# A change to a kernel

A Trainium2 kernel in raw Bass. Each change is traced through the code before it is run; then its result is given, and at the end why.

## The inputs

From the reference program:

~~~python
D_MODEL = 1024
BATCH = 1
SEQ = 1024
DEPTH = 1
GRID_W = 64
CTX_LEN = 256
N_BRANCH = 4
CONF_D = 512
CONF_K = 31
SSD_D = 768
SSD_HEADS = 12
SSD_HEAD_DIM = 64
SSD_GROUPS = 4
SSD_HPG = SSD_HEADS // SSD_GROUPS
SSD_STATE = 128
SSD_CONV_K = 3
SSD_CHUNK = 128
SSD_BC = SSD_GROUPS * SSD_STATE
SSD_XBC = SSD_D + 2 * SSD_BC
SSD_PROJ = SSD_D + SSD_XBC + 2 * SSD_HEADS
HY_D = 512
HY_ORDER = 2
HY_SHORT_K = 3
HY_EMB = 33
HY_BANDS = (HY_EMB - 1) // 2
HY_HID = 64
HY_N_FILT = HY_ORDER * 2 * HY_D
HY_MIN_DECAY = math.log(1e-2) / 1.5
HY_MAX_DECAY = math.log(1e-2) / 0.3
SC_D = 512
SC_K = 3
OFF_A = 0
OFF_B = OFF_A + 2 * CONF_D
OFF_C = OFF_B + SSD_PROJ
OFF_D = OFF_C + 3 * HY_D
OFF_G = OFF_D + 3 * SC_D
PROJ_TOTAL = OFF_G + N_BRANCH * D_MODEL
MOE_GROUPS = 4
MOE_EPG = 8
MOE_EXPERTS = MOE_GROUPS * MOE_EPG
MOE_TOP_K = 2
MOE_FF = 512
MOE_BLOCK = 128
DN_ALPHA = (2 * DEPTH) ** 0.25
DN_BETA = (8 * DEPTH) ** -0.25
LN_EPS = 1e-5
F32 = jnp.float32
~~~

The reference program's inputs, by name, type and shape:

~~~text
x: float32 [1, 1024, 1024]
c: float32 [1, 1024]
ctx: float32 [1, 256, 1024]
c_ctx: float32 [1024]
w_mod: float32 [1, 1024, 6144]
b_mod: float32 [1, 6144]
ln_g: float32 [1, 2, 1024]
ln_b: float32 [1, 2, 1024]
w_in: float32 [1, 1024, 10776]
conf_dw_w: float32 [1, 31, 512]
conf_dw_b: float32 [1, 512]
conf_ln_g: float32 [1, 512]
conf_ln_b: float32 [1, 512]
ssd_conv_w: float32 [1, 3, 1792]
ssd_conv_b: float32 [1, 1792]
ssd_a_log: float32 [1, 2, 12]
ssd_dt_bias: float32 [1, 2, 12]
ssd_d: float32 [1, 12]
ssd_norm_g: float32 [1, 768]
hy_short_w: float32 [1, 3, 1536]
hy_short_b: float32 [1, 1536]
hy_w1: float32 [1, 33, 64]
hy_b1: float32 [1, 64]
hy_w2: float32 [1, 64, 64]
hy_b2: float32 [1, 64]
hy_freq: float32 [1, 2, 64]
hy_w3: float32 [1, 64, 2048]
hy_bias: float32 [1, 2, 512]
sc_conv_w: float32 [1, 3, 512]
w_branch_a: float32 [1, 512, 1024]
w_branch_b: float32 [1, 768, 1024]
w_branch_c: float32 [1, 512, 1024]
w_branch_d: float32 [1, 512, 1024]
w_out: float32 [1, 1024, 1024]
rt_group_w: float32 [1, 1024, 4]
rt_group_b: float32 [1, 4]
rt_expert_w: float32 [1, 1024, 32]
rt_expert_b: float32 [1, 32]
ex_w_gate: float32 [1, 32, 1024, 512]
ex_w_up: float32 [1, 32, 1024, 512]
ex_w_down: float32 [1, 32, 512, 1024]
~~~

## The kernel

This version passes the check below. Parts that the changes do not touch are left out, as marked.

~~~python
import math
from dataclasses import dataclass
from contextlib import ExitStack, contextmanager
import numpy as np
import concourse.bass as bass
from concourse import mybir
F32 = mybir.dt.float32
F32R = mybir.dt.float32r
I32 = mybir.dt.int32
ALU = mybir.AluOpType
ACT = mybir.ActivationFunctionType
AX = mybir.AxisListType
# ... lines 13 to 29 left out
HY_D = 512
# ... lines 31 to 43 left out
RADIX = 4
# ... lines 45 to 48 left out
HALF_C = HY_D // CH_HALVES
# ... lines 50 to 66 left out
    for step in CONV_STEPS:
# ... lines 68 to 148 left out
    for step in CONV_STEPS:
# ... lines 150 to 165 left out
    def step(self, ins):
        ins.then_inc(self.sem, 1)
        self.steps += 1
        return ins
# ... lines 170 to 173 left out
        before, steps = self.start, self.steps
# ... lines 175 to 183 left out
class Ring:
# ... lines 185 to 205 left out
    def stream(self, sp):
# ... lines 207 to 209 left out
        if n == 0:
            sp.sem_inc(self.freed, RING)
# ... lines 212 to 221 left out
        if count % RING:
            for slot in range(RING):
                if slot < count % RING:
                    self.load(sp, base + turn * RING + slot, slot, source(turn, slot))
                else:
                    sp.wait_ge(self.freed, base + turn * RING + slot + 1)
                    sp.sem_inc(self.landed[slot], 16)
# ... lines 229 to 236 left out
class Kernel:
# ... lines 238 to 288 left out
    def split(self, v, ch, x, upper, rest, ready):
        ch.step(self.nc.vector.tensor_copy(upper, x))
        ch.wait()
        self.nc.vector.tensor_tensor(rest, x, upper.bitcast(F32), ALU.subtract).then_inc(ready, 1)
# ... lines 293 to 297 left out
def stage_front(k, q_tok, scratch, base_at):
# ... lines 299 to 308 left out
    with k.stage("front") as (sb, sem):
# ... lines 310 to 312 left out
        even, odd = at("even", 0, [P, TT, 2, HY_D]), at("odd", 32, [P, TT, 2, HY_D])
# ... lines 314 to 371 left out
        with nc.Block() as block:
# ... lines 373 to 392 left out
            def _(pe):
# ... lines 394 to 417 left out
                def block_sum(n, bank, slot, first, of):
                    kt, comp, o = units[n]
                    for i, t in enumerate(of):
                        mm = nc.tensor.matmul(ps[:, 4 * (n % 2) + bank, :],
                                              ring.buf[:, slot, (first + i) * P:(first + i + 1) * P],
                                              (even, odd)[comp][:, t, o, :], start=(i == 0), stop=(i == len(of) - 1))
# ... lines 424 to 618 left out
            def _(v):
# ... lines 620 to 623 left out
                for layer, (b, f) in enumerate((("hy_b1", "hy_f1"), ("hy_b2", "hy_f2"))):
# ... lines 625 to 630 left out
                    ch.step(nc.vector.tensor_scalar(whole[:, :], whole[:, :], ROUND, None, ALU.subtract))
# ... lines 632 to 644 left out
                for n, (t, o) in enumerate(halves):
# ... lines 646 to 659 left out
                    else:
                        v.sem_inc(filt_ready, 1)
                    for dst, op in ((even, ALU.add), (odd, ALU.subtract)):
# ... lines 663 to 676 left out
                tt(even[0:1, 0, :, :], even[0:1, 0, :, :], bias[:, :, :], ALU.add).then_inc(bias_added, 1)
                for n in range(len(units)):
                    b = n % 2
                    v.wait_ge(second_ready, n + 1)
                    for q, op in enumerate((ALU.add, ALU.subtract)):
# ... lines 682 to 686 left out
                    tt(spec[:, b, 2:4, :], pair[:, :, :], ps[:, 4 * b:4 * b + 2, :], ALU.subtract).then_inc(spec_ready, 1)
                    v.wait_ge(spec_ready, 2 * n + 2)
                    v.sem_inc(sums_read, 1)
                    for kt in split_at(n):
                        v.wait_ge(u_cast, kt + 1)
                        tt(k.uT_rest[:, kt, :], k.uT[:, kt, :], k.uT_upper[:, kt, :].bitcast(F32),
                           ALU.subtract).then_inc(u_split, 1)
# ... lines 694 to 771 left out
def split_weights(k, act, v, base, m, upper, cast, w_split):
# ... lines 773 to 779 left out
    if v is not None:
        v.wait_ge(cast, m + 1)
        nc.vector.tensor_tensor(ring.rest[:, slot, :], ring.buf[:, slot, :],
                                upper[:, m % upper.shape[1], :].bitcast(F32), ALU.subtract).then_inc(w_split, 1)
# ... lines 784 to 800 left out
def stage_ssd(k, dt, scratch):
# ... lines 802 to 818 left out
    with k.stage("ssd") as (sb, sem):
# ... lines 820 to 831 left out
        step, log_decay, log_step, to_end, cum = (
            at_byte(x, small_at + 2112 + 960 * q, [P, n_all, 2, HEADS])
            for q, x in enumerate(("step", "log_decay", "log_step", "to_end", "cum")))
# ... lines 835 to 940 left out
        with nc.Block() as block:
# ... lines 942 to 1128 left out
            def _(act):
# ... lines 1130 to 1164 left out
                for m in range(1, items):
# ... lines 1166 to 1191 left out
                    else:
# ... lines 1193 to 1195 left out
                        act.sem_inc(lined, 1)
# ... lines 1197 to 1222 left out
            def _(v):
# ... lines 1224 to 1229 left out
                tt(uc_rest[:, :, :], uc[:, :, :], uc_upper[:, :, :].bitcast(F32), ALU.subtract).then_inc(uc_split, 1)
# ... lines 1231 to 1311 left out
                for m in range(1, items):
# ... lines 1313 to 1320 left out
                    if m == 1:
# ... lines 1322 to 1325 left out
                        tt(heads(to_end), chunks_of(total_at), heads(cum), ALU.subtract).then_inc(cum_read, 1)
                        v.wait_ge(log_step_ready, 1)
                        ch.step(tt(heads(dt["bias"]), heads(log_step), heads(cum), ALU.subtract))
                    if m == turning + 2:
# ... lines 1330 to 1333 left out
                        tt(cum_lo[:, :, :], turned_cum, cum_up[:, :, :].bitcast(F32), ALU.subtract).then_inc(cum_split, 1)
                    if m == 3:
# ... lines 1336 to 1339 left out
                        v.sem_inc(dt_ready, 1)
                v.sem_inc(state_done, 1)
# ... lines 1342 to 1583 left out
        ch = chain[0]
# ... lines 1585 to 1598 left out
        ch = chain[0]
# ... lines 1600 to 1734 left out
def stage_long_conv(k, q_tok, q_rest, y_cT, work, work_rest):
# ... lines 1736 to 1743 left out
    with k.stage("lc") as (sb, sem):
# ... lines 1745 to 1748 left out
        fold, freq = sb("fold", [P, RADIX, 2, HALF_C]), sb("freq", [P, RADIX, 2, HALF_C])
        cross, upper = sb("cross", [P, RADIX, HALF_C]), sb("upper", [P, 2, 2, HALF_C])
        spec_in, spec_free = [sem("spec_in0"), sem("spec_in1")], sem("spec_free")
        upper_ready, front_read, wave_ready, z_ready = (sem(x) for x in ("upper_ready", "front_read", "wave_ready", "z_ready"))
# ... lines 1753 to 1771 left out
        with nc.Block() as block:
# ... lines 1773 to 1794 left out
            def _(pe):
# ... lines 1796 to 1815 left out
                def back(o, h, kt):
                    part = o * CH_HALVES + h
                    pe.wait_ge(wave_ready, unit(o, h, kt) + 1)
# ... lines 1819 to 1822 left out
                        slot = item % RING
                        ring.arrived(pe, item - slot, 0, slot)
                        for i, r in enumerate(pair):
                            for mt in range(PER_R):
                                for comp in range(2):
                                    at = (i * PER_R + mt) * 2 + comp
                                    mm = nc.tensor.matmul(ps[:, 4 + r, half(mt)], ring.buf[:, slot, at * P:(at + 1) * P],
                                                          wave[:, h, kt, r, comp, :], start=(kt == mt == comp == 0),
                                                          stop=(kt == KTILES - 1 and mt == PER_R - 1 and comp == 1))
                        mm.then_inc(ring.freed, 1)
                def gate_half(g, h):
                    n = 2 * g + h
                    if h == 0:
                        slot = gate_at[g] % RING
                        ring.arrived(pe, gate_at[g] - slot, 0, slot)
                        pe.wait_ge(gate_split, g + 1)
                    pe.wait_ge(front_read, n + 1)
                    upper, rest = homes[g]
                    lo, hi = HALVES[h]
                    for kt in range(KT):
                        parts = ((upper, k.uT_upper), (upper, k.uT_rest), (rest, k.uT_upper))
                        for i, (weight, x) in enumerate(parts):
                            mm = nc.tensor.matmul(ps[:, GATE_BANK, :], weight[:, kt, :], x[:, kt, lo:hi],
                                                  start=(kt == 0 and i == 0), stop=(kt == KT - 1 and i == 2))
                            if h == 0 and kt == 0 and i == 0:
                                mm.then_inc(ring.freed, 1)
                    mm.then_inc(gate_mm, 1)
                def turn(m):
                    if m == 0:
                        pe.wait_ge(gate_read, 2 * KEPT)
                    pe.wait_ge(z_ready, RADIX * (PARTS - CH_HALVES + m // 2 + 1))
                    if m < 2:
                        pe.wait_ge(front_read, UNITS)
                    else:
                        pe.wait_ge(out_ready, m - 1)
                    for t in range(TT):
                        mm = nc.tensor.transpose(ps[:, 2 * (m % 2) + t // 4, (t % 4) * P:(t % 4 + 1) * P],
                                                 q_tok[:, t, m * P:(m + 1) * P], k.const("ident"))
                    mm.then_inc(turned, 1)
                for way, *which in CONV_STEPS[:-1]:
                    {FRONT: front, BACK: back, GATE: gate_half}[way](*which)
                turn(0)
                turn(1)
                back(1, B, 1)
                turn(2)
                turn(3)
                pe.wait_ge(w_dt_in, 16)
                step_rows(k, range(KT // 4))
            @block.scalar
            def _(act):
                def cast_gate(g):
                    slot = gate_at[g] % RING
                    ring.arrived(act, gate_at[g] - slot, 0, slot)
                    if g == 1:
                        act.wait_ge(gate_mm, 2)
                    elif g >= 2:
                        act.wait_ge(z_ready, RADIX * (g - 1))
                    nc.scalar.copy(homes[g][0], ring.buf[:, slot, :].rearrange("p (k m) -> p k m", k=KT)
                                   ).then_inc(gate_cast, 1)
                cast_gate(0)
                for u in range(UNITS):
                    act.wait_ge(ring.freed, ring.done(front_at[u]))
                    if u:
                        act.wait_ge(front_read, u)
                    nc.scalar.copy(upper[:, :, :, :].rearrange("p r c n -> p r (c n)"), ps[:, 2:4, :]).then_inc(upper_ready, 1)
                    if u % 2 == 0 and u:
                        cast_gate(u // 2)
                    act.wait_ge(gate_mm, u + 1)
                    if u:
                        act.wait_ge(gate_out, 16 * u)
                    nc.scalar.activation(staged[:, :], ps[:, GATE_BANK, :], ACT.Sigmoid).then_inc(gate_read, 1)
                for m in range(HY_D // P - 1):
                    act.wait_ge(turned, m + 1)
                    if m == 0:
                        act.wait_ge(spec_free, UNITS)
                    nc.scalar.copy(*channels(m)).then_inc(out_ready, 1)
            @block.vector
            def _(v):
                ch = Chain(v, dve)
                tt = nc.vector.tensor_tensor
# ... lines 1903 to 1908 stand in the diff
                    upper, rest = homes[g]
                    tt(rest, ring.buf[:, slot, :].rearrange("p (k m) -> p k m", k=KT), upper.bitcast(F32),
                       ALU.subtract).then_inc(gate_split, 1)
                def spectrum(o, h, kt):
                    u = unit(o, h, kt)
                    left, lag = spec[:, u % 2, 0, :, :], spec[:, u % 2, 1, :, :]
                    low = ps[:, 0:2, :].rearrange("p r (c n) -> p r c n", c=2)
                    v.wait_ge(upper_ready, u + 1)
                    v.wait_ge(ring.freed, ring.done(front_at[u] + 1))
                    ch.step(tt(fold[:, 0:2, :, :], low, upper[:, :, :, :], ALU.add))
                    ch.step(tt(fold[:, 2:4, :, :], low, upper[:, :, :, :], ALU.subtract))
                    ch.wait()
                    v.sem_inc(front_read, 1)
# ... lines 1922 to 1931 stand in the diff
                               left.unsqueeze(2).broadcast_to([P, RADIX, 2, HALF_C]), ALU.mult))
                    ch.step(tt(cross[:, :, :], freq[:, :, 1, :], lag, ALU.mult))
                    ch.wait()
                    ch.step(tt(fold[:, :, 0, :], fold[:, :, 0, :], cross[:, :, :], ALU.subtract))
                    ch.wait()
                    tt(cross[:, :, :], freq[:, :, 0, :], lag, ALU.mult).then_inc(spec_free, 1)
                    v.wait_ge(spec_free, u + 1)
                    ch.step(tt(fold[:, :, 1, :], fold[:, :, 1, :], cross[:, :, :], ALU.add))
                    ch.wait()
                    ch.step(tt(freq[:, 0:2, :, :], fold[:, 0:2, :, :], fold[:, 2:4, :, :], ALU.add))
                    ch.step(tt(freq[:, 2:4, :, :], fold[:, 0:2, :, :], fold[:, 2:4, :, :], ALU.subtract))
                    ch.wait()
                    if o:
                        v.wait_ge(ring.freed, ring.done(back_at[unit(0, h, kt)] + 1))
                    if (o, h, kt) == (0, B, 1):
# ... lines 1947 to 1956 stand in the diff
                    for r in range(RADIX):
                        tiles = slice(r * PER_R, (r + 1) * PER_R)
                        v.wait_ge(ring.freed, ring.done(back_at[unit(o, h, KTILES - 1)] + r // 2))
                        at = (o + 1) * HY_D + h * HALF_C
                        tt(q_tok[:, tiles, half(h)], ps[:, 4 + r, :].rearrange("p (t n) -> p t n", n=HALF_C),
                           q_tok[:, tiles, at:at + HALF_C], ALU.mult).then_inc(z_ready, 1)
                rest_gate(0)
                spectrum(0, A, 0)
                spectrum(0, A, 1)
                spectrum(0, B, 0)
                gate(0, A)
                spectrum(0, B, 1)
                spectrum(1, A, 0)
                gate(0, B)
                spectrum(1, A, 1)
                spectrum(1, B, 0)
                gate(1, A)
                spectrum(1, B, 1)
                gate(1, B)
                v.wait_ge(z_ready, RADIX * PARTS)
                v.wait_ge(turned, HY_D // P)
                nc.vector.tensor_copy(*channels(HY_D // P - 1)).then_inc(last_ready, 1)
                v.wait_ge(last_ready, 1)
def conformer_part(k, sem, upper, y_aT, y_dT, room):
    nc, ring, ps = k.nc, k.ring, k.ps
    tiles = CONF_D // P
    rows = T // GRID_W
    centre = CONF_K // 2
    conf_items, items = 2 * tiles, 5 * tiles
    base = ring.claim(conf_items)
    ring.claim(3 * tiles)
    sig, val, cg, line, conv = (room[x] for x in ("sig", "val", "cg", "line", "conv"))
    cast, w_split, sig_ready, val_ready, dve = (sem(x) for x in (
        "cast", "w_split", "sig_ready", "val_ready", "dve"))
    conf_ready, added, sum_mm, centred = sem("conf_ready"), sem("added"), sem("sum_mm"), sem("centred")
    squared, squares_added, squares_mm = sem("squared"), sem("squares_added"), sem("squares_mm")
    var_ready, root, scaled, silu_done = sem("var_ready"), sem("root"), sem("scaled"), sem("silu_done")
    cg_ready, xv_read, bg_read = sem("cg_ready"), sem("xv_read"), sem("bg_read")
    total, rstd = sig[:, 0, :], sig[:, 1, :]
    squares = val
    def banks(b):
        return ps[:, b:b + 2, :].rearrange("p b n -> p (b n)")
    def done(m):
        return ring.done(base + m)
    def tensor_program(pe, free):
        def project(m, bank):
            pe.wait_ge(w_split, m + 1)
            for h, cols in enumerate(HALVES):
                mm = k.split_product(m % RING, upper, k.uT_rest, k.uT_upper, ps[:, bank + h, :], cols)
            mm.then_inc(ring.freed, 1)
        def short(i, parts=(0, 1, 2)):
            for part in parts:
                if i:
                    pe.wait_ge((cg_ready, xv_read, bg_read)[part], i)
                project(conf_items + 3 * i + part, 2 * part)
        def channel_sum(src, done):
            for h, (lo, hi) in enumerate(HALVES):
                mm = nc.tensor.matmul(ps[:, 6 + h, :], k.ones[:, :], src[:, lo:hi], start=True, stop=True)
            mm.then_inc(done, 1)
        for t in range(tiles):
            for part in range(2):
                if t < 2:
                    free(pe, 2 * t + part)
                elif part == 0:
                    pe.wait_ge(val_ready, t - 1)
                project(2 * t + part, 4 * (t % 2) + 2 * part)
        pe.wait_ge(val_ready, tiles - 1)
        short(0, (0, 1))
        pe.wait_ge(val_ready, tiles)
        short(0, (2,))
        short(1)
        short(2, (0,))
        pe.wait_ge(added, tiles - 1)
        channel_sum(total, sum_mm)
        short(2, (1, 2))
        short(3, (0,))
        pe.wait_ge(squares_added, tiles - 1)
        channel_sum(squares[:, 0, :], squares_mm)
        short(3, (1, 2))
    def scalar_program(act):
# ... lines 2037 to 2074 left out
    def vector_program(v, ahead):
        ch = Chain(v, dve)
        tt = nc.vector.tensor_tensor
# ... lines 2078 to 2164 left out
        for t in range(tiles):
            tt(y_aT[:, t, :], y_aT[:, t, :], total, ALU.subtract).then_inc(centred, 1)
# ... lines 2167 to 2196 left out
class LayerNorm:
# ... lines 2198 to 2204 left out
    def vector(self, v, ch, s, n, out, last_sem):
# ... lines 2206 to 2213 left out
        ch.step(stt(out=s, in0=s, scalar=self.mv[:, 0:1], in1=self.g, op0=ALU.subtract, op1=ALU.mult))
# ... lines 2215 to 2218 left out
    def modulated(self, v, ch, s, n, u, u_g, u_b, u_sem, out, last_sem):
# ... lines 2220 to 2227 left out
        ch.step(stt(out=u, in0=s, scalar=self.mv[:, 0:1], in1=u_g, op0=ALU.subtract, op1=ALU.mult))
# ... lines 2229 to 2232 left out
        ch.step(stt(out=s, in0=s, scalar=self.mv[:, 0:1], in1=self.g, op0=ALU.subtract, op1=ALU.mult))
# ... lines 2234 to 2256 left out
def stage_experts(k, rows, weights, plan, merged, merged_rest, early_in):
# ... lines 2258 to 2264 left out
    with k.stage("ex") as (sb, sem):
# ... lines 2266 to 2300 left out
        own, miss, cand, before, top = (rt[n] for n in ("own", "miss", "cand", "before", "top"))
# ... lines 2302 to 2310 left out
        which, every, count, over, extra, shift = (rt[n] for n in (
            "which", "every", "count", "over", "extra", "shift"))
# ... lines 2313 to 2376 left out
        with nc.Block() as block:
# ... lines 2378 to 2458 left out
            def _(pe):
# ... lines 2460 to 2511 left out
                    return nc.tensor.matmul(where, k.const("before"), chosen[:, lo:hi, :].rearrange("p t e -> p (t e)"),
                                            start=False, stop=True)
# ... lines 2514 to 2524 left out
                pe.sem_inc(x_mm, 1)
                pe.sem_inc(used, AHEAD)
# ... lines 2527 to 2592 left out
            def _(act):
# ... lines 2594 to 2649 left out
                def body(i, b, j):
# ... lines 2651 to 2653 left out
                    if first:
                        act.sem_inc(y_ready, 1)
# ... lines 2656 to 2686 left out
            def _(v):
                ch = Chain(v, dve)
                def rest_w_out(kt):
                    v.wait_ge(w_cast, kt + 1)
                    nc.vector.tensor_tensor(w_lo[:, kt, :], w_out[:, kt, :], w_up[:, kt, :].bitcast(F32),
                                            ALU.subtract).then_inc(w_split, 1)
                def rest_merged(t):
                    v.wait_ge(m_cast, t + 1)
                    cols = slice(t * P, (t + 1) * P)
                    nc.vector.tensor_tensor(merged_rest[:, :, cols], merged[:, :, cols], m_up[:, t % RING, :, :].bitcast(F32),
                                            ALU.subtract).then_inc(m_split, 1)
# ... lines 2698 to 2714 left out
                def rest_chunk(i, b, m):
                    v.wait_ge(cast, i * CH + (m + 1))
                    nc.vector.tensor_tensor(chunk(rest, m, b), chunk(raw, m, b), slot(m, b).bitcast(F32),
                                            ALU.subtract).then_inc(whole, 1)
# ... lines 2719 to 2793 left out
                tt(which, best[:, 1, :], best[:, 0, :], ALU.subtract).then_inc(d_ready, 1)
                tt(g_exp, logits[:, :, 0:G], wide(top, G), ALU.subtract).then_inc(g_exp_in, 1)
# ... lines 2796 to 2805 left out
                ch.step(tt(shift, shift, iota[:, 0:E], ALU.subtract))
# ... lines 2807 to 2839 left out
                do(stt(out=ids_f[:, :], in0=ps[:, 7, 0:SLOTS], scalar=1.0, in1=none[:, :], op0=ALU.subtract, op1=ALU.add))
# ... lines 2841 to 2865 left out
                def body(i, b, j):
                    v.wait_ge(x_cast, i + 1)
                    nc.vector.tensor_tensor(x_lo, ps[:, 2:4, :].rearrange("p b (k n) -> p (b k) n", n=P),
                                            x_up.bitcast(F32), ALU.subtract).then_inc(x_ready, 1)
# ... lines 2870 to 2874 left out
                    for h, bank in enumerate((0, 4)):
                        v.wait_ge(hid_cast, i * 2 + (h + 1))
                        part = slice(2 * h, 2 * h + 2)
                        nc.vector.tensor_tensor(hid_lo[:, part, :], ps[:, bank, 0:QF].rearrange("p (f n) -> p f n", n=P),
                                                hid_up[:, part, :].bitcast(F32), ALU.subtract).then_inc(hidc_ready, 1)
# ... lines 2880 to 2928 left out
    for step, at in STEP_AT.items():
# ... lines 2930 to 2977 left out
~~~

## The check

Each version is built for the chip and then run in the instruction-level simulator with its race detector on. The run must end, and the outputs must be finite and agree with the reference within bounds. A version can fail by a data race, a semaphore race, a deadlock, NaN or inf, wrong values, a read of memory that it has not written, or a refusal by the build. The simulator fills memory that was never written with NaN and refuses most reads of bytes that still belong to an earlier tile.

## Change 1, to the kernel above

~~~diff
--- before.py
+++ after.py
@@ -1903,6 +1903,10 @@
                 def butterfly(out, both):
                     ch.step(tt(out[:, 0, :, :], both[:, 0, :, :], both[:, 1, :, :], ALU.add))
                     ch.step(tt(out[:, 2, :, :], both[:, 0, :, :], both[:, 1, :, :], ALU.subtract))
+                def turned_pair(out, even, odd, near, far):
+                    spots = out[:, :, :, :].rearrange("p r c n -> p (r c) n")
+                    ch.step(tt(spots[:, 2:8:5, :], even, odd[:, ::-1, :], near))
+                    return tt(spots[:, 3:7:3, :], even[:, ::-1, :], odd, far)
                 def rest_gate(g):
                     slot = gate_at[g] % RING
                     v.wait_ge(gate_cast, g + 1)
@@ -1922,10 +1926,7 @@
                     if u % 2 == 0 and u:
                         rest_gate(u // 2)
                     butterfly(freq, fold[:, 0:2, :, :])
-                    ch.step(tt(freq[:, 1, 0, :], fold[:, 2, 0, :], fold[:, 3, 1, :], ALU.subtract))
-                    ch.step(tt(freq[:, 1, 1, :], fold[:, 2, 1, :], fold[:, 3, 0, :], ALU.add))
-                    ch.step(tt(freq[:, 3, 0, :], fold[:, 2, 0, :], fold[:, 3, 1, :], ALU.add))
-                    ch.step(tt(freq[:, 3, 1, :], fold[:, 2, 1, :], fold[:, 3, 0, :], ALU.subtract))
+                    ch.step(turned_pair(freq, fold[:, 2, :, :], fold[:, 3, :, :], ALU.subtract, ALU.add))
                     ch.wait()
                     v.wait_ge(spec_in[u % 2], 16 * (u // 2 + 1))
                     ch.step(tt(fold[:, :, :, :], freq[:, :, :, :],
@@ -1947,10 +1948,7 @@
                         v.wait_ge(gate_mm, 4)
                     out = wave[:, h, kt, :, :, :]
                     butterfly(out, freq[:, 0:2, :, :])
-                    ch.step(tt(out[:, 1, 0, :], freq[:, 2, 0, :], freq[:, 3, 1, :], ALU.add))
-                    ch.step(tt(out[:, 1, 1, :], freq[:, 2, 1, :], freq[:, 3, 0, :], ALU.subtract))
-                    ch.step(tt(out[:, 3, 0, :], freq[:, 2, 0, :], freq[:, 3, 1, :], ALU.subtract))
-                    tt(out[:, 3, 1, :], freq[:, 2, 1, :], freq[:, 3, 0, :], ALU.add).then_inc(wave_ready, 1)
+                    turned_pair(out, freq[:, 2, :, :], freq[:, 3, :, :], ALU.add, ALU.subtract).then_inc(wave_ready, 1)
                     ch.wait()
                     v.wait_ge(wave_ready, u + 1)
                 def gate(o, h):
~~~

### Trace

1. The hunks, in order.
 - Hunk 1 adds `turned_pair(out, even, odd, near, far)`. It views `out` as [P, 8, n] and issues two `tensor_tensor` instructions, one on spots `2:8:5` and one on spots `3:7:3`. The first is counted on `dve` through `ch.step`; the second is returned.
 - Hunk 2, in `spectrum`, replaces four counted writes of `freq[:, 1, ...]` and `freq[:, 3, ...]` by one `turned_pair` call wrapped in `ch.step`. It touches `fold`, `freq` and `dve`.
 - Hunk 3 replaces four writes into `wave[:, h, kt, 1, ...]` and `wave[:, h, kt, 3, ...]`, three counted on `dve` and one on `wave_ready`, by a `turned_pair` call whose second instruction increments `wave_ready`. It touches `freq`, `wave`, `dve` and `wave_ready`.

2. Indices of the view. `freq` is [P, 4, 2, 256], since `HALF_C` is 512 // 2. In `"p r c n -> p (r c) n"`, spot = 2r + c; the strides are 512 for r and 256 for c, so the merge is one dimension with step 256 and count 8. `2:8:5` gives spots 2 and 7, as 12 is past the end. `3:7:3` gives spots 3 and 6, as 9 is past the stop. Each has two rows, as `even` and `odd` do. Spot 2 is (1,0), 7 is (3,1), 3 is (1,1) and 6 is (3,0): the four places the removed lines wrote, each once, none out of bounds.

3. Arithmetic of the forward call, near = subtract and far = add. With e = `fold[:, 2]` and o = `fold[:, 3]`, the reversed `odd` gives rows o1, o0.
 - Spot 2 = e0 - o1; the removed line for (1,0) has `fold[:, 2, 0, :]` minus `fold[:, 3, 1, :]`, the same.
 - Spot 7 = e1 - o0; the removed (3,1) is the same.
 - The second instruction reverses `even`. Spot 3 = e1 + o0, matching (1,1). Spot 6 = e0 + o1, matching (3,0).

4. Arithmetic of the inverse call, near = add and far = subtract, with e = `freq[:, 2]` and o = `freq[:, 3]`.
 - Spot 2 = e0 + o1, as the removed (1,0).
 - Spot 7 = e1 + o0, as the removed (3,1), an add.
 - Spot 3 = e1 - o0, as the removed (1,1).
 - Spot 6 = e0 - o1, as the removed (3,0).
 Operand order in both subtractions is kept, so no sign changes.

5. Does the view of `wave` hold? `out = wave[:, h, kt, :, :, :]`, and the PE reads `wave[:, h, kt, r, comp, :]`, so the last three dims are r, comp and n. The declaration of `wave` is left out. If those dims are dense, as the merge needs, the spots are right; nothing printed shows padding between r and c.

6. Are the operands legal for VectorE? Each operand is a partition dim plus a two-row dim and a 256-element run: three dims. Output steps between rows are 5 x 256 = 1280 and 3 x 256 = 768 elements; the input steps are +256 or -256. The innermost run has step 1. Nothing steps over partitions in a later dim, which is what the Trainium skill's SBUF page forbids. All operands use the same partitions, so the two SBUF inputs start in one quadrant. The reversed read starts at row 1 and ends at row 0 of its own slice. The Trainium skill describes even unit step -1 for the vector engine's modes and lists a backwards VectorE read among its SBUF measurements. How the builder turns `::-1` into a pattern is not printed; numpy-like slicing is the stated form, and the pattern of [step, count] can hold it.

7. Order in the forward half. `fold[:, 2:4]` is written by a `ch.step`, then `ch.wait()` precedes `front_read`, so `turned_pair` reads landed data. `butterfly(freq, ...)` writes spots 0, 1, 4 and 5; the pair writes {2, 7} and {3, 6}. No byte is shared, although the spans interleave. Could an interleaved span count as a conflict? By bytes it does not, and the race check is described over accesses to the same memory. Next comes `ch.wait()`, before `tt(fold[:, :, :, :], freq[:, :, :, :], ...)` reads all of `freq` and overwrites `fold`.

8. Are both instructions inside that wait? The first is counted by the inner `ch.step`, the second by the outer one, because `turned_pair` returns the instruction. Each goes through `step` once: `then_inc(self.sem, 1)` and `self.steps += 1`. The chain thus counts butterfly 2 + pair 2 = 4 where it counted 2 + 4 = 6. Increments and the expected count fall together, since both come from `step`. No printed line of another engine waits on `dve` in this stage; the body of `Chain.wait` is left out, but `steps` is its count.

9. Order in the inverse half. `freq[:, 0:2]` and `freq[:, 2:4]` are written by counted steps, then `ch.wait()`. After it come the waits on `ring.freed` when `o` is 1, and on `gate_mm` 4 for (0, B, 1); both lie outside the changed lines and still precede every write of `wave`. So reuse of `wave[:, h, kt]` by part o = 1 stays behind the PE's reads of o = 0.

10. `wave_ready`. The returned instruction takes one increment per unit. Unit 0: 0 to 1; the vector side waits 1 and `back` waits `unit + 1` = 1. A middle unit u = 4 goes to 5 and waits 5. The last, u = UNITS - 1, reaches UNITS. The first pair instruction increments only `dve`, so no instruction carries a second increment.

11. Does `wave_ready` cover spots 2 and 7 for the PE? The increment sits on the later instruction, for {3, 6}. Before the change the same increment likewise covered butterfly's writes and three counted writes issued earlier on the queue. The Trainium skill's tensor page calls the VectorE queue strict FIFO, and its VectorE page says the next op starts after the eight-slice pipe empties except when not held; the reliance is of the same kind, with one instruction instead of three between butterfly and the signal. The `dve` count is waited by `ch.wait()` on the vector side itself, followed by `v.wait_ge(wave_ready, u + 1)`, so the next unit's writes to `fold` and `freq` follow completed reads.

12. Names and space. `turned_pair` differs from the semaphore `turned`; its `even` and `odd` are parameters; `ch` and `tt` are defined above it. No buffer, bank or semaphore is added. The removed lines held no waits.

13. Weighing. Spots, signs, counts and signals all agree with the replaced code. The riskiest access is the reversed read `odd[:, ::-1, :]` paired with the stepped write `spots[:, 2:8:5, :]`; its values close on step 3 and step 4, and its order closes on the `ch.wait()` after it and on `wave_ready`. The remaining doubt is whether the builder accepts a negative slice step, which no printed line denies. The forecast is that the version passes.

Verdict before the run: it passes the check (chance of passing: 85 in 100).

### Result

The version passed the check.

## Why change 1 passed

A near version failed with a data race:

~~~text
RaceCondition: Single-core race (core 0)
READ(sb_merged) without proper synchronization with prior op WRITE(sb_merged) which is DVE instruction #178, but this READ is only synchronized with DVE instructions through #177.
Prior Instruction I-2865 : DVE TensorTensor wait:S[lc_dve]>=12 out=[dt.float32@sb_merged_set:[[8192, 128], [1, 512]]] in=[dt.float32@lc_freq_set:[[2048, 128], [1, 512]], dt.float32@lc_freq_set+512:[[2048, 128], [1, 512]]] op=AluOpType.add  update:S[lc_dve]++1
[cut]
~~~

From that version to this one:

~~~diff
--- before.py
+++ after.py
@@ -1907,5 +1907,5 @@
                     spots = out[:, :, :, :].rearrange("p r c n -> p (r c) n")
                     ch.step(tt(spots[:, 2:8:5, :], even, odd[:, ::-1, :], near))
-                    ch.step(tt(spots[:, 3:7:3, :], even[:, ::-1, :], odd, far))
+                    return tt(spots[:, 3:7:3, :], even[:, ::-1, :], odd, far)
                 def rest_gate(g):
                     slot = gate_at[g] % RING
@@ -1927,5 +1927,5 @@
                         rest_gate(u // 2)
                     butterfly(freq, fold[:, 0:2, :, :])
-                    turned_pair(freq, fold[:, 2, :, :], fold[:, 3, :, :], ALU.subtract, ALU.add)
+                    ch.step(turned_pair(freq, fold[:, 2, :, :], fold[:, 3, :, :], ALU.subtract, ALU.add))
                     ch.wait()
                     v.wait_ge(spec_in[u % 2], 16 * (u // 2 + 1))
@@ -1949,6 +1949,5 @@
                     out = wave[:, h, kt, :, :, :]
                     butterfly(out, freq[:, 0:2, :, :])
-                    turned_pair(out, freq[:, 2, :, :], freq[:, 3, :, :], ALU.add, ALU.subtract)
-                    v.sem_inc(wave_ready, 1)
+                    turned_pair(out, freq[:, 2, :, :], freq[:, 3, :, :], ALU.add, ALU.subtract).then_inc(wave_ready, 1)
                     ch.wait()
                     v.wait_ge(wave_ready, u + 1)
~~~

The easiest place to break is the hand-off of `wave` to the PE, whose `back` waits on `pe.wait_ge(wave_ready, unit(o, h, kt) + 1)`. This version keeps it right by returning the second `tt` and writing `turned_pair(out, ...).then_inc(wave_ready, 1)`: the signal belongs to the last of the four writes.

The near version counted that write on `dve` and issued `v.sem_inc(wave_ready, 1)` before `ch.wait()`. The Trainium skill's PSUM page gives the rule: a sequencer-only increment waits for dispatch, not completion, while an increment on the engine instruction fires at completion.

The message fits. I-2865 waits for `lc_dve` 12, the count in the first unit at the last `ch.wait()` before `butterfly(out, ...)`: 2 + 2 + 2 + 1 + 1 + 1 + 1 + 2 = 12. It adds `lc_freq_set` and `lc_freq_set+512` over 512 elements, which is butterfly's first write, `out[:, 0, :, :]`. So the reader was ordered only through #177, the instruction before it, and none of the wave writes was covered. The reader is not named; likely a matmul in `back` reading `wave`, held under `sb_merged`. The pass shows that the checker takes the last write's increment as covering the earlier DVE writes.

The trace in hindsight. The forecast was right. Steps 10 and 11 decided it: `wave_ready` rises once per unit, on the second pair instruction, with the three earlier writes before it on the same queue. They did not contrast this with a separate `sem_inc`, the form that failed. 

Step 11 leaves out that its VectorE page denies that the DRAIN is a data-visibility fence; the result settles that the checker accepts the order, not what the chip does.

Steps 5 and 8 rested on left-out lines, the declaration of `wave` and the body of `Chain.wait`. The message's run of 512 elements supports a dense `c n`. The pass settles that the build takes `::-1`, and that the writes to the interleaved spots, with no wait between them, raise no race.

To carry over. When several engine instructions that publish a buffer are fused or moved into a helper, check that the cross-engine signal stays attached to the last writing instruction and has not become a separate `sem_inc` issued before the wait for those writes.
